# A change to a kernel

A Trainium2 kernel in Tile for eight cores. Each change is traced through the code before it is run; then its result is given, and at the end why.

## The inputs

From the reference program:

~~~python
D_MODEL = 1024
BATCH = 1
SEQ = 256
DEPTH = 2
NORM_EPS = 1e-6
CONV_WIDTH = 4
DN_HEADS = 4
DN_HEAD_DIM = 128
DN_WIDTH = DN_HEADS * DN_HEAD_DIM
DN_CHUNK = 64
MB_HEADS = 4
MB_HEAD_DIM = 128
MB_WIDTH = MB_HEADS * MB_HEAD_DIM
MB_BLOCK = 256
MB_TOP_K = 3
MB_QUERY_BLOCK = 16
MB_SCALE = MB_HEAD_DIM ** -0.5
ROPE_THETA = 500000.0
ROPE_DIMS = MB_HEAD_DIM // 4
LRU_WIDTH = 512
LRU_GROUPS = 8
LRU_GROUP_DIM = LRU_WIDTH // LRU_GROUPS
LRU_C = 8.0
N_BRANCH = 3
FFN_HIDDEN = -(-8 * D_MODEL // (3 * 256)) * 256
IN_SPLIT_WIDTHS = (DN_WIDTH, DN_WIDTH, DN_WIDTH, DN_WIDTH, DN_HEADS, DN_HEADS,
                   MB_WIDTH, MB_WIDTH, MB_WIDTH, LRU_WIDTH, LRU_WIDTH, N_BRANCH * D_MODEL)
IN_COLS = sum(IN_SPLIT_WIDTHS)
kernel_name = 'hybrid_deltanet_moba_rglru_block'
~~~

The reference program's inputs, by name, type and shape, before any split over the cores:

~~~text
x: bfloat16 [1, 256, 1024]
norm_mix: bfloat16 [2, 1024]
w_in: bfloat16 [2, 1024, 7688]
b_gate: bfloat16 [2, 3072]
dn_conv: bfloat16 [2, 4, 1536]
dn_a_log: bfloat16 [2, 4]
dn_dt_bias: bfloat16 [2, 4]
dn_norm: bfloat16 [2, 128]
dn_out: bfloat16 [2, 512, 1024]
mb_out: bfloat16 [2, 512, 1024]
lru_conv_w: bfloat16 [2, 4, 512]
lru_conv_b: bfloat16 [2, 512]
lru_w_r: bfloat16 [2, 8, 64, 64]
lru_b_r: bfloat16 [2, 512]
lru_w_i: bfloat16 [2, 8, 64, 64]
lru_b_i: bfloat16 [2, 512]
lru_lambda: bfloat16 [2, 512]
lru_out: bfloat16 [2, 512, 1024]
w_o: bfloat16 [2, 1024, 1024]
norm_ffn: bfloat16 [2, 1024]
ffn_in: bfloat16 [2, 1024, 5632]
ffn_down: bfloat16 [2, 2816, 1024]
norm_final: bfloat16 [1024]
~~~

## The kernel

This version passes the check below. Parts that the changes do not touch are left out, as marked.

~~~python
import math
import numpy as np
import ml_dtypes
import concourse.bass as bass
from concourse import mybir
BF = mybir.dt.bfloat16
F32 = mybir.dt.float32
I32 = mybir.dt.int32
A = mybir.AluOpType
F = mybir.ActivationFunctionType
AX = mybir.AxisListType
GROUP = [list(range(8))]
ALL = ("core_a", "core_b", "hbm")
T = 256
PRI = 400
TS = 260
XS = 258
EPS = 1e-6
LN_EXP = "natural_log_exp_and_others"
def input_shard_spec():
    return {
        "dn_a_log": (None, ("core_a", "core_b")),
        "dn_dt_bias": (None, ("core_a", "core_b")),
        "dn_norm": (None, "hbm"),
        "dn_out": (None, None, ALL),
        "mb_out": (None, None, ALL),
        "lru_out": (None, None, ALL),
        "w_o": (None, None, ALL),
        "lru_conv_w": (None, None, ALL),
        "lru_conv_b": (None, ALL),
        "lru_w_r": (None, ALL, None, None),
        "lru_b_r": (None, ALL),
        "lru_w_i": (None, ALL, None, None),
        "lru_b_i": (None, ALL),
        "lru_lambda": (None, ALL),
        "ffn_down": (None, ALL, None),
    }
def _tables():
    p = np.arange(128)
    same16 = (p[:, None] // 16) == (p[None, :] // 16)
# ... lines 41 to 61 left out
def kernel(tc, ins, outs):
# ... lines 63 to 70 left out
    NOSYNC = mybir.DependencyInfo(mybir.DependencyClass.NoSync, mybir.DependencyReason.DATA)
    with tc.sbuf_pool(name="w", bufs=1) as wp, tc.sbuf_pool(name="s", bufs=1) as sp, \
            tc.psum_pool(name="pp", bufs=1) as pp:
        def ps_pj():
            return pp.tile([128, 512], F32, name="pj", tag="pj", bufs=4)
        def ps_dn():
            return pp.tile([128, 512], F32, name="dn", tag="dn", bufs=4)
        last_mm = {}
        def after(i, j, why):
            tc.add_manual_dep(i.ins, j.ins.name, NOSYNC, reason=why)
        def mm(key, o, lhsT, rhs, start, stop, chain=False):
            i = nc.tensor.matmul(o, lhsT, rhs, start=start, stop=stop)
            prev = last_mm.get(id(key))
            if prev is not None and (start or chain):
                after(i, prev[1], "bank order")
            last_mm[id(key)] = (key, i)
            return i
        def group(key, o, pairs):
            n = len(pairs)
            for i, (l, r) in enumerate(pairs):
                mm(key, o, l, r, i == 0, i == n - 1)
        act = nc.scalar.activation
        ts = nc.vector.tensor_scalar
        stt = nc.vector.scalar_tensor_tensor
        tt = nc.vector.tensor_tensor
        def warm(n, behind=None):
            p = ps_dn()
            for _ in range(n):
                i = mm(p, p[:], ones[:], junkw[:], True, True)
                if behind is not None:
                    after(i, behind, "idle")
        tanhs = []
        in_set = [None]
        def ln_exp_set(behind=None):
            if in_set[0] is None or tanhs:
                i = nc.scalar.preload_act_table_set(LN_EXP)
                for j in tanhs + ([behind] if behind is not None else []):
                    after(i, j, "table set")
                tanhs.clear()
                in_set[0] = i
            return in_set[0]
        def tanh_set(*behind):
            i = nc.scalar.preload_act_table_set("exp_and_others")
            for j in behind:
                after(i, j, "table set")
            tanhs.append(i)
            return i
        def act_after(pre, *a, **k):
            i = act(*a, **k)
            after(i, pre, "table set")
            return i
        def tanh(*a, **k):
            i = act(a[0], a[1], F.Tanh, **k)
            tanhs.append(i)
            return i
        x = ins["x"]
        pre = ln_exp_set()
        ones = wp.tile([128, 128], BF, name="ones")
        nc.vector.memset(ones[:], 1.0)
        junkw = wp.tile([128, 512], BF, name="junkw")
        nc.vector.memset(junkw[:], 1.0)
        warm(14)
        xt = sp.tile([128, 2, 1024], BF, name="xt", tag="xg")
        xsrc = x[0].rearrange("(h p) d -> p h d", p=128)
        cb = wp.tile([128, 1056], BF, name="cb")
        rowA = wp.tile([64, 128], BF, name="rowA")
        rowN = wp.tile([8, 128], BF, name="rowN")
        rowB = wp.tile([32, 128], BF, name="rowB")
        adt = wp.tile([1, 4], BF, name="adt")
# ... lines 140 to 150 left out
        ident = cb[:, 0:128]
# ... lines 152 to 156 left out
        cr = wp.tile([32, 512], F32, name="cr")
# ... lines 158 to 160 left out
        phase = [0]
        def load(o, i):
            if phase[0] == 0:
                dq.dma_start(out=o, in_=i)
            else:
                held[phase[0]].append((o, i))
        def release(n, behind):
            for o, i in held[n]:
                d = dq.dma_start(out=o, in_=i)
                tc.add_manual_dep(d.ins, behind.ins.name, mybir.DependencyInfo(
                    mybir.DependencyClass.Sync, mybir.DependencyReason.DATA), reason="loads behind an exchange")
        W = []
        K0, Q0, V0, LY0, LX0, Z0, MV0, MQ0, MK0, G0 = 0, 128, 256, 384, 448, 512, 576, 640, 768, 896
        for l in range(2):
            w = {}
            win = wp.tile([128, 8, 1280], BF, name=f"win{l}")
            wab = wp.tile([128, 8, 8], BF, name=f"wab{l}")
            src = ins["w_in"][l].rearrange("(k p) c -> p k c", p=128)
            def ld(c0, n, off):
                load(win[:, :, c0:c0 + n], src[:, :, bass.ds(off, n)])
            phase[0] = l
# ... lines 182 to 197 left out
            wri = wp.tile([128, 2, 64], BF, name=f"wri{l}")
# ... lines 199 to 218 left out
            if l == 0:
                xown = wp.tile([128, 2, 128], BF, name="xown")
                load(xown[:], x[0, :, bass.ds(pid * 128, 128)].rearrange("(h p) d -> p h d", p=128))
            phase[0] = 2 * l
            wout = wp.tile([128, 2, 8, 128], BF, name=f"wout{l}")
# ... lines 224 to 226 left out
            wo = wp.tile([128, 8, 128], BF, name=f"wo{l}")
            load(wo[:], ins["w_o"][l].rearrange("(k p) d -> p k d", p=128))
            wfi = wp.tile([128, 8, 704], BF, name=f"wfi{l}")
# ... lines 230 to 232 left out
            wfd = wp.tile([128, 3, 1024], BF, name=f"wfd{l}")
# ... lines 234 to 238 left out
        nf = wp.tile([128, 256], BF, name="nf")
        nfs = ins["norm_final"].rearrange("(f c) -> f c", f=4)
        load(nf[:], nfs.unsqueeze(0).to_broadcast([32, 4, 256]))
        epsc = wp.tile([128, 1], F32, name="epsc")
        nc.vector.memset(epsc[:], EPS)
        cf = wp.tile([128, 512], F32, name="cf")
        tri2 = cf[:, 0:256]
        onesf = cf[:, 128:256]
        strict = cf[:, 256:384]
        identf = cf[:, 384:512]
# ... lines 249 to 252 left out
        grpB = wp.tile([128, 128], F32, name="grpB")
        nc.gpsimd.tensor_copy(grpB[:], cb[:, 928:1056])
        lnh = wp.tile([128, 1], F32, name="lnh")
        nc.vector.memset(lnh[:], math.log(0.5))
        tiny = wp.tile([128, 1], F32, name="tiny")
        nc.vector.memset(tiny[:], 1.0e-30)
        powc = wp.tile([128, 4], F32, name="powc")
        nc.gpsimd.memset(powc[:, 0:2], 0.5)
        nc.gpsimd.memset(powc[:, 2:4], -0.5)
        cs = sp.tile([128, 3, TS], BF, name="cs", bufs=1)
        nc.gpsimd.memset(cs[:, :, 0:4], 0.0)
        lxs = sp.tile([128, TS], BF, name="lxs", bufs=1)
        nc.gpsimd.memset(lxs[:, 0:4], 0.0)
        xs = sp.tile([128, 2, 1024], BF, name="xs", tag="xn", bufs=1)
        st0 = wp.tile([128, 8], F32, name="st0")
        act_after(pre, xs[:, 0, :], xt[:, 0, :], F.Square, accum_out=st0[:, 0:1])
        stt(out=xs[:, 1, 0:512], in0=xt[:, 1, 0:512], scalar=1.0, in1=xt[:, 1, 0:512], op0=A.mult, op1=A.mult, accum_out=st0[:, 1:2])
        act_after(pre, xs[:, 1, 512:1024], xt[:, 1, 512:1024], F.Square, accum_out=st0[:, 4:5])
        tt(out=st0[:, 1:2], in0=st0[:, 1:2], in1=st0[:, 4:5], op=A.add)
# ... lines 272 to 277 left out
        colN = wp.tile([128, 8], F32, name="colN")
        colN_i = nc.vector.tensor_copy(colN[:], pca[:, 0:8])
        after(colN_i, xs_i, "tokens first")
        xw = sp.tile([128, 8, XS], BF, name="xw")
        for k in range(0, 8, 2):
            pt = ps_pj()[:].bitcast(BF)
            for kk in range(2):
                for hh in range(2):
                    nc.tensor.transpose(pt[:, kk * 256 + hh * 128:kk * 256 + hh * 128 + 128],
                                        xs[:, hh, (k + kk) * 128:(k + kk + 1) * 128], ident)
            ts(out=xw[:, k, 0:T], in0=pt[:, 0:256], scalar1=colN[:, k:k + 1], scalar2=None, op0=A.mult)
            act(xw[:, k + 1, 0:T], pt[:, 256:512], F.Identity, scale=colN[:, k + 1:k + 2])
        pca = ps_dn()[:].bitcast(BF)
        nc.tensor.transpose(pca[:, 0:64], rowA[:], cb[0:64, 0:64])
        colA = wp.tile([128, 64], F32, name="colA")
        nc.vector.tensor_copy(colA[:], pca[:, 0:64])
        pad = ps_pj()
        mm(pad, pad[:, 0:4], ones[0:1, :], adt[:], True, True)
        dtv = wp.tile([128, 2, 2], F32, name="dtv")
        nc.vector.memset(dtv[:], 0.0)
        nc.vector.tensor_copy(dtv[:, :, 0], pad[:, 2:4])
        nea = wp.tile([128, 2], F32, name="nea")
        act_after(pre, nea[:], pad[:, 0:2], F.Exp)
        ts(out=nea[:], in0=nea[:], scalar1=-1.0, scalar2=None, op0=A.mult)
        dc = wp.tile([128, 16], F32, name="dc")
        tl = wp.tile([128, 4], F32, name="tl")
# ... lines 304 to 306 left out
        ts(out=tl[:, 2:4], in0=colA[:, 32:34], scalar1=-1.0, scalar2=0.0, op0=A.mult, op1=A.max)
        tt(out=tl[:, 0:2], in0=tl[:, 0:2], in1=tl[:, 2:4], op=A.add)
        ts(out=dc[:, 4:6], in0=tl[:, 0:2], scalar1=4.0, scalar2=None, op0=A.mult)
        ts(out=dc[:, 6:8], in0=tl[:, 0:2], scalar1=-4.0, scalar2=None, op0=A.mult)
        for l in range(2):
            w = W[l]
            diag = wp.tile([128, 12, 128], BF, name=f"diag{l}")
# ... lines 314 to 320 left out
            wab2 = wp.tile([128, 8, 2], BF, name=f"wab2{l}")
            w.update(wab2=wab2)
        def wab_pick(l):
            srcab = W[l]["wab"][:].rearrange("p k (a h) -> p k a h", a=2)[:, :, :, bass.ds(head, 1)]
            i = nc.vector.tensor_copy(W[l]["wab2"][:, :, 0:1], srcab[:, :, 0, :])
            if l == 0:
                after(i, colN_i, "tokens first")
            ts(out=W[l]["wab2"][:, :, 1:2], in0=srcab[:, :, 1, :], scalar1=-1.0, scalar2=None, op0=A.mult)
        wab_pick(0)
        colB = wp.tile([128, 32], F32, name="colB")
        def setup_late():
# ... lines 332 to 337 left out
            for l in range(2):
                ldiag = wp.tile([128, 4, 64], BF, name=f"ldiag{l}")
                for i in range(4 if l == 0 else 0):
                    c0 = 9 + 4 * l + i
                    nc.gpsimd.tensor_scalar(out=ldiag[64:128, i, :], in0=cb[64:128, 64:128], scalar1=colB[64:128, c0:c0 + 1], scalar2=1.0, op0=A.mult, op1=A.mult)
                W[l].update(ldiag=ldiag)
        xres = sp.tile([128, T], F32, name="xres")
        sel = wp.tile([128, 1024], BF, name="sel")
        def gather(dst, srct, **kw):
            with tc.collective(replica_groups=GROUP, shared_outs=[dst], sems=1) as cc:
                (r,) = cc.sems
                inc = cc.remote_dma_broadcast_einops(dst, srct, remote_sem=r, repeat="R p f -> S p R f")
                cc.wait_inc(r, inc, acquire=[dst])
        last_send = [None]
        def send_tile(xr, colw, name):
            xb = sp.tile([128, XS], BF, name=name, bufs=1)
            xsq = sp.tile([128, T], BF, name="xsq", bufs=1)
            act(xsq[:], xr[:], F.Square)
            pst = ps_dn()
            for b in range(2):
                mm(pst, pst[:, b:b + 1], xsq[:, b * 128:(b + 1) * 128], ones[:, 0:1], True, True)
            last_send[0] = last_mm[id(pst)][1]
            ts(out=xb[:, 0:T], in0=xr[:], scalar1=colw, scalar2=None, op0=A.mult)
            nc.vector.tensor_copy(xb[:, T:XS], pst[:, 0:2])
            return xb
        red = [None]
        rb_mm = [None, None]
        def rstd_of(xg):
            rc = sp.tile([128, 4], F32, name="rc", bufs=2)
            red[0] = nc.vector.tensor_reduce(out=rc[:, 0:2], in_=xg[:, :, T:XS].rearrange("p r b -> p b r"), axis=AX.X, op=A.add)
            p = ln_exp_set()
            act_after(p, rc[:, 2:4], rc[:, 0:2], F.Ln, scale=1.0 / 1024, bias=epsc[:])
            act(rc[:, 2:4], rc[:, 2:4], F.Exp, scale=-0.5)
            dg = sp.tile([128, T], F32, name="dg", bufs=1)
            ps = ps_dn()
            for b in range(2):
                ts(out=dg[:, b * 128:(b + 1) * 128], in0=identf, scalar1=rc[:, 2 + b:3 + b], scalar2=None, op0=A.mult)
                rb_mm[0] = mm(ps, ps[:, b * 128:(b + 1) * 128], onesf, dg[:, b * 128:(b + 1) * 128], True, True)
            rb = sp.tile([128, T], F32, name="rb")
            rb_mm[1] = nc.vector.tensor_copy(rb[:], ps[:, 0:T])
            return rc[:, 2:4], rb
        for l in range(2):
          with tc.manual_schedule(engines={nc.tensor.engine}):
            w = W[l]
            win = w["win"]
            diag = w["diag"]
            wab2 = w["wab2"]
            pab = ps_dn()
            pk = ps_dn()
            def ab(b, k):
                mm(pab, pab[:, 2 * b:2 * b + 2], xw[:, k, b * 128:(b + 1) * 128], wab2[:, k, :], k == 0, k == 7)
            for k in range(8):
                ab(0, k)
                if l == 0:
                    mm(pk, pk[:, 0:T], win[:, k, K0:K0 + 128], xw[:, k, 0:T], k == 0, k == 7)
            for k in range(8):
                ab(1, k)
            if l:
                group(pk, pk[:, 0:T], [(win[:, k, K0:K0 + 128], xw[:, k, 0:T]) for k in range(8)])
            if l:
                with tc.high_priority(offset=PRI):
                    rcol, rb = rstd_of(xw)
                release(2, red[0])
            else:
                rcol = rb = None
            def evac_rb(o, p):
                if rb is None:
                    return act(o, p, F.Copy)
                return tt(out=o, in0=p, in1=rb[:], op=A.mult)
            evac_i = [None]
            def evac(b, ps, n, name):
                t = sp.tile([128, 384], BF, name=f"{name}{b}", tag=f"sv{b}", bufs=4)
                if b == 0:
                    nc.vector.tensor_copy(t[:, 0:n], ps[:, 0:n])
                else:
                    evac_i[0] = act(t[:, 0:n], ps[:, 0:n], F.Copy)
                return t
            def proj(p, o, c0, src, ks):
                for k in ks:
                    mm(p, o, win[:, k, c0:c0 + 128], src[:, k, 0:T], k == 0, k == 7)
            H = slice(64, 128)
            L = slice(0, 64)
            ALLK = range(8)
            tk = sp.tile([128, 3, T], F32, name="tk", bufs=1)
            kq = sp.tile([128, 2, T], BF, name="kq", bufs=1)
            sqkq = sp.tile([128, 2, T], BF, name="sqkq", bufs=1)
            snd2 = sp.tile([128, T], BF, name="snd2", bufs=1)
            pv = ps_pj()
            proj(pv, pv[:, 0:T], V0, xw, ALLK)
            with tc.high_priority(offset=PRI):
                yab = sp.tile([128, 2, 2], F32, name="yab", bufs=1)
# ... lines 429 to 435 left out
                lab = sp.tile([128, 2, 2], F32, name="lab", bufs=1)
# ... lines 437 to 442 left out
                spl = sp.tile([128, 2, 2], F32, name="spl", bufs=1)
# ... lines 444 to 446 left out
                beta = sp.tile([128, 2], F32, name="beta", bufs=1)
                t_set = tanh_set(last_ln)
                act(beta[:], spl[:, :, 1], F.Exp, scale=-1.0)
                gcol = sp.tile([128, 2], F32, name="gcol", bufs=1)
# ... lines 451 to 453 left out
                gm = sp.tile([128, 3, 128], F32, name="gm", bufs=1)
# ... lines 455 to 473 left out
                ee = sp.tile([128, 384], F32, name="ee", bufs=1)
                after(act(ee[:], pe[:, 0:384], F.Exp), sq0, "keys first")
                ssk = sp.tile([128, 6], F32, name="ssk", bufs=1)
# ... lines 477 to 479 left out
                e16 = sp.tile([128, 2, 128], F32, name="e16", bufs=1)
                eof = sp.tile([128, 2, 128], F32, name="eof", bufs=1)
# ... lines 482 to 484 left out
                nud = sp.tile([128, 2, 128], BF, name="nud", bufs=1)
                nuo = sp.tile([128, 2, 128], BF, name="nuo", bufs=1)
                nld = sp.tile([128, 2, 128], BF, name="nld", bufs=1)
                nao = sp.tile([128, 2, 128], BF, name="nao", bufs=1)
                for b in range(2):
                    nud_i = stt(out=nud[:, b, :], in0=pks[b][:, 0:128], scalar=ssk[:, 4 + b:5 + b], in1=e16[:, b, :], op0=A.mult, op1=A.mult)
            if l:
                xn = sp.tile([128, 8, T], BF, name="xn", tag="xn", bufs=1)
                for k in range(8):
                    nc.gpsimd.tensor_tensor(out=xn[:, k, :], in0=xw[:, k, 0:T], in1=rb[:], op=A.mult)
            else:
                xn = xw
            plx = ps_pj()
            proj(plx, plx[:, 0:T], LY0, xw, ALLK)
            ly = lxs[L, 4:TS]
            evac_rb(cs[:, 2, 4:TS], pv[:, 0:T])
            group(pv, pv[:, T:2 * T], [(diag[:, 8 + j, :], cs[:, 2, 1 + j:1 + j + T]) for j in range(4)])
            after(tanh(tk[:, 2, :], pv[:, T:2 * T], scale=0.5), sq0, "keys first")
            vs = sp.tile([128, T], BF, name="vs", bufs=1)
            stt(out=vs[:], in0=tk[:, 2, :], scalar=1.0, in1=pv[:, T:2 * T], op0=A.add, op1=A.mult)
            evac_rb(lxs[:, 4:TS], plx[:, 0:T])
            with tc.high_priority(offset=PRI):
                nrm = sp.tile([128, 2], F32, name="nrm", bufs=1)
# ... lines 508 to 518 left out
                dpos = sp.tile([128, 2], F32, name="dpos", bufs=1)
# ... lines 520 to 561 left out
            qk = sp.tile([128, 2, T], BF, name="qk", bufs=1)
            act(qk[:].rearrange("p a t -> p (a t)"), pmq[:], F.Copy)
            group(plx, plx[H, T:2 * T], [(w["ldiag"][H, j, :], lxs[H, 1 + j:1 + j + T]) for j in range(4)])
            xc = sp.tile([128, T], BF, name="xc", bufs=1)
            act(xc[H, :], plx[H, T:2 * T], F.Identity, bias=colB[H, 17 + l:18 + l])
            gy = sp.tile([128, 2, T], F32, name="gy", bufs=1)
# ... lines 568 to 579 left out
            vb = sp.tile([128, 2, 128], BF, name="vb", bufs=1)
# ... lines 581 to 586 left out
            r2 = sp.tile([32, 2, T], F32, name="r2", bufs=1)
            nc.gpsimd.tensor_tensor(out=r2[:], in0=qk[0:32], in1=cosT.unsqueeze(1).to_broadcast([32, 2, T]), op=A.mult)
            r1 = sp.tile([32, 2, T], F32, name="r1", bufs=1)
# ... lines 590 to 606 left out
            tr = sp.tile([128, 2, T], F32, name="tr", bufs=1)
            tanh(tr[H, 0, :], pri[H, 0:T], scale=0.5, bias=dc[H, l:l + 1])
            tanh(tr[H, 1, :], pri[H, T:2 * T], scale=0.5, bias=dc[H, 2 + l:3 + l])
            la = sp.tile([128, 4, T], F32, name="la", bufs=1)
# ... lines 611 to 614 left out
            ui = sp.tile([128, T], F32, name="ui", bufs=1)
# ... lines 616 to 629 left out
            sm = sp.tile([128, 384], F32, name="sm", bufs=1)
            mx = sp.tile([128, 6], F32, name="mx", bufs=1)
            sc = 128 ** -0.5
            pn = sp.tile([128, 384], BF, name="pn", bufs=1)
# ... lines 634 to 647 left out
            with tc.high_priority(offset=PRI):
                for b in range(2):
# ... lines 650 to 653 left out
                    s7.append(evac(b, ps, 256, "s7"))
            pzm = ps_pj()
            zm = sp.tile([128, 2, 128], BF, name="zm", bufs=1)
            def zproj(b, ks):
                for k in ks:
                    mm(pzm, pzm[:, b * 128:(b + 1) * 128], xn[:, k, b * 128:(b + 1) * 128], win[:, k, Z0:Z0 + 128], k == 0, k == 7)
            zproj(0, ALLK)
            zproj(1, ALLK)
            act(zm[:].rearrange("p a t -> p (a t)"), pzm[:, 0:256], F.Copy)
            tz = sp.tile([128, 2, 64], F32, name="tz", bufs=1)
            tanh(tz[:], zm[:, :, 0:64], scale=0.5)
            zg = sp.tile([128, 2, 64], F32, name="zg", bufs=1)
            stt(out=zg[:], in0=tz[:], scalar=1.0, in1=zm[:, :, 0:64], op0=A.add, op1=A.mult)
            m0 = sp.tile([128, 512], BF, name="m0", bufs=1)
            m1 = sp.tile([128, 256], BF, name="m1", bufs=1)
# ... lines 669 to 685 left out
            hs = sp.tile([128, T], F32, name="hs", bufs=1)
            nc.vector.tensor_tensor_scan(hs[H, :], la[H, 0, :], ui[H, :], 0.0, op0=A.mult, op1=A.add)
            stt(out=snd2[H, :], in0=gy[H, 0, :], scalar=0.5, in1=hs[H, :], op0=A.mult, op1=A.mult)
            tg = sp.tile([128, 3, T], BF, name="tg", bufs=1)
            pgs = {}
            def gate(b, ks=ALLK):
                if b not in pgs:
                    pgs[b] = ps_pj()
                proj(pgs[b], pgs[b][:, 0:T], G0 + 128 * b, xn, ks)
            with tc.high_priority(offset=PRI):
# ... lines 696 to 698 left out
                rv = sp.tile([128, 128], BF, name="rv", bufs=1)
                tt(out=rv[:], in0=vb[:, 1, :], in1=ps[:, 0:128], op=A.subtract)
            gate(1, range(4))
            with tc.high_priority(offset=PRI):
                ps2 = ps_dn()
                group(ps2, ps2[:, 0:128], [(t22, m1[:, 128:256])])
                mt = sp.tile([128, 128], BF, name="mt", bufs=1)
# ... lines 706 to 715 left out
            eq = sp.tile([128, 2], F32, name="eq", bufs=1)
# ... lines 717 to 720 left out
            pT = sp.tile([128, 384], BF, name="pT", bufs=1)
# ... lines 722 to 726 left out
            with tc.high_priority(offset=PRI):
                ssq = sp.tile([128, 6], F32, name="ssq", bufs=1)
                jk = sp.tile([128, 2, 128], BF, name="jk", bufs=1)
# ... lines 730 to 734 left out
                og = sp.tile([128, 2, 64], BF, name="og", bufs=1)
# ... lines 736 to 738 left out
            with tc.high_priority(offset=PRI):
# ... lines 740 to 742 left out
                snd = sp.tile([64, T], BF, name="snd", bufs=1)
# ... lines 744 to 752 left out
            ml = sp.tile([128, 8, T], BF, name="ml", tag="ml", bufs=1)
            dn8 = sp.tile([64, 8, T], BF, name="dn8", bufs=1)
            with tc.collective(replica_groups=GROUP, shared_outs=[ml[:], dn8[:]], sems=2) as cc:
                ra, rd = cc.sems
                inca = cc.remote_dma_broadcast_einops(ml[:], snd2[:], remote_sem=ra, repeat="R p f -> S p R f")
                incd = cc.remote_dma_broadcast_einops(dn8[:], snd[:], remote_sem=rd, repeat="R p f -> S p R f")
                cc.wait_inc(ra, inca, acquire=[ml[:]])
                cc.wait_inc(rd, incd, acquire=[dn8[:]])
            wout = w["wout"]
            mix = sp.tile([128, T], BF, name="mix", bufs=1)
            tmpm = sp.tile([128, T], BF, name="tmpm", bufs=2)
# ... lines 764 to 766 left out
            pyl = ps_pj()
            group(pyl, pyl[:, 0:T], [(wout[64:128, 1, s, :], ml[64:128, s, :]) for s in range(8)])
            stt(out=tmpm[:], in0=tg[:, 2, :], scalar=1.0, in1=pyl[:, 0:T], op0=A.add, op1=A.mult)
            tt(out=mix[:], in0=mix[:], in1=tmpm[:], op=A.add)
            pyd = ps_pj()
            group(pyd, pyd[:, 0:T], [(wout[0:64, 0, s, :], dn8[:, s, :]) for s in range(8)])
            tmpm = sp.tile([128, T], BF, name="tmpm", bufs=2)
            stt(out=tmpm[:], in0=tg[:, 0, :], scalar=1.0, in1=pyd[:, 0:T], op0=A.add, op1=A.mult)
            mixb = sp.tile([128, T], BF, name="mixb", bufs=1)
            warm(12, last_mm[id(pyd)][1])
            mixi = tt(out=mixb[:], in0=mix[:], in1=tmpm[:], op=A.add)
            if l == 0:
                after(nc.vector.memset(sel[:], 0.0), mixi, "later")
                ts(out=sel[:, bass.ds(pid * 128, 128)], in0=ident, scalar1=2.0, scalar2=None, op0=A.mult)
                for i in range(12):
                    c0 = 8 + 8 * (i // 4) + 4 + i % 4
                    after(ts(out=W[1]["diag"][:, i, :], in0=ident, scalar1=colA[:, c0:c0 + 1], scalar2=None, op0=A.mult), mixi, "later")
                for i in range(4):
                    after(ts(out=W[1]["ldiag"][64:128, i, :], in0=cb[64:128, 64:128], scalar1=colB[64:128, 13 + i:14 + i], scalar2=None, op0=A.mult), mixi, "later")
                wab_pick(1)
            mg = sp.tile([128, 8, T], BF, name="mg", tag="mg", bufs=1)
            gather(mg[:], mixb[:])
            pwo = ps_pj()
            group(pwo, pwo[:, 0:T], [(w["wo"][:, k, :], mg[:, k, :]) for k in range(8)])
            xm = sp.tile([128, T], F32, name="xm")
            stt(out=xm[:], in0=pwo[:, 0:T], scalar=0.5, in1=xres[:], op0=A.mult, op1=A.add)
            xmb = send_tile(xm, colB[:, l:l + 1], "xmb")
            pds = [ps_pj() for _ in range(4)]
            if l:
                xhi = sp.tile([128, T], BF, name="xhi", bufs=1)
                nc.gpsimd.tensor_copy(xhi[:], xm[:])
                xlo = sp.tile([128, T], BF, name="xlo", bufs=1)
                nc.gpsimd.tensor_tensor(out=xlo[:], in0=xm[:], in1=xhi[:], op=A.subtract)
                for i in range(4):
                    tb = slice(i // 2, T, 2)
                    db = slice(i % 2 * 512, i % 2 * 512 + 512)
                    mm(pds[i], pds[i][:], xhi[:, tb], sel[:, db], True, False)
                    mm(pds[i], pds[i][:], xlo[:, tb], sel[:, db], False, False)
            warm(2 if l else 11, last_send[0])
            xg = sp.tile([128, 8, XS], BF, name="xg", tag="xg")
            gather(xg[:], xmb[:])
            pfs = []
            ms = (128, 128, 96)
            def ffn_in(j, i, ks):
                m = ms[j]
                if ks[0] == 0:
                    pfs.append(ps_dn())
                p = pfs[2 * j + i]
                for k in ks:
                    mm(p, p[0:m, 0:T], w["wfi"][:, k, i * 352 + j * 128:i * 352 + j * 128 + m], xg[:, k, 0:T], k == 0, k == 7)
            ffn_in(0, 0, range(8))
            ffn_in(0, 1, range(2))
            with tc.high_priority(offset=PRI):
                _, rf = rstd_of(xg)
            if l == 0:
                release(1, red[0])
            ffn_in(0, 1, range(2, 8))
            at = sp.tile([128, 3, T], BF, name="at", bufs=1)
            wfd = w["wfd"]
            part = sp.tile([128, 8 * T], BF, name="part", tag="xn", bufs=1)
# ... lines 827 to 829 left out
            for j, m in enumerate(ms):
                yy = sp.tile([128, 2, T], F32, name="yy", bufs=2)
                tf = sp.tile([128, T], F32, name="tf", bufs=2)
# ... lines 833 to 835 left out
                if j < 2:
                    nc.gpsimd.tensor_tensor(out=yy[0:m, 1, :], in0=yy[0:m, 1, :], in1=yy[0:m, 0, :], op=A.mult)
                else:
                    tt(out=yy[0:m, 1, :], in0=yy[0:m, 1, :], in1=yy[0:m, 0, :], op=A.mult)
                stt(out=at[0:m, j, :], in0=tf[0:m], scalar=1.0, in1=yy[0:m, 1, :], op0=A.add, op1=A.mult)
            for j, m in enumerate(ms):
                for i in range(4):
                    if l:
                        tb = slice(i // 2, T, 2)
                        db = slice(i % 2 * 512, i % 2 * 512 + 512)
                        mm(pds[i], pds[i][:], at[0:m, j, tb], wfd[0:m, j, db], False, j == 2)
                    else:
                        for h in range(2):
                            sl = 2 * i + h
                            mm(pds[i], pds[i][:, h * T:(h + 1) * T], wfd[0:m, j, sl * 128:(sl + 1) * 128], at[0:m, j, :], j == 0 and h == 0, j == 2 and h == 1, True)
            for i in range(4):
                if i % 2 == 0:
                    nc.vector.tensor_copy(part[:, i * 512:(i + 1) * 512], pds[i][:])
                else:
                    act(part[:, i * 512:(i + 1) * 512], pds[i][:], F.Copy)
            warm(9, last_mm[id(pds[3])][1])
            if l == 0:
                rec = sp.tile([128, 8, T], BF, name="rec", tag="ml", bufs=1)
                with tc.collective(replica_groups=GROUP, shared_outs=[rec[:]], sems=1) as cc:
                    (r,) = cc.sems
                    inc = cc.remote_dma_broadcast_einops(rec[:], part[:].rearrange("p (s f) -> p s f", s=8), remote_sem=r, rearrange="R p S f -> S p R f")
                    cc.wait_inc(r, inc, acquire=[rec[:]])
                psum = ps_pj()
                group(psum, psum[:, 0:T], [(ident, rec[:, s, :]) for s in range(8)])
                xres = sp.tile([128, T], F32, name="xres")
                stt(out=xres[:], in0=psum[:, 0:T], scalar=0.5, in1=xm[:], op0=A.mult, op1=A.add)
                xrb = send_tile(xres, colB[:, 2:3], "xrb")
                warm(9, last_send[0])
                xw = sp.tile([128, 8, XS], BF, name="xw")
                gather(xw[:], xrb[:])
            else:
                rec = sp.tile([128, 8, T], BF, name="rec", tag="ml", bufs=1)
                with tc.collective(replica_groups=GROUP, shared_outs=[rec[:]], sems=1) as cc:
                    (r,) = cc.sems
                    inc = cc.remote_dma_broadcast_einops(rec[:], part[:].rearrange("p (h d) -> p h d", h=2), remote_sem=r,
                                                         rearrange="R (S a) h (f1 f2) -> S (a h f1) R f2",
                                                         sizes={"f1": 4, "h": 2, "a": 16})
                    cc.wait_inc(r, inc, acquire=[rec[:]])
                psum = ps_pj()
                group(psum, psum[:, 0:T], [(ident, rec[:, s, :]) for s in range(8)])
                ssq = sp.tile([128, 2], F32, name="ssf", bufs=1)
                junk2 = sp.tile([128, T], F32, name="junk2", bufs=1)
# ... lines 883 to 887 left out
                fin = sp.tile([128, T], BF, name="fin", bufs=1)
                nc.vector.scalar_tensor_tensor(out=fin[:], in0=psum[:, 0:T], scalar=ssq[:, 1:2], in1=nf[:], op0=A.mult, op1=A.mult)
                fg = sp.tile([128, 8, T], BF, name="fg", tag="mg", bufs=1)
                ov = out.rearrange("b (R q) (f1 f2) -> b (q f1) R f2", q=32, f1=4)
                with tc.collective(replica_groups=GROUP, shared_outs=[fg[0:64], fg[64:128]], sems=2) as cc:
# ... lines 893 to 896 left out
                    for hh in range(2):
                        cc.wait_inc(cc.sems[hh], incs[hh], acquire=[fg[hh * 64:hh * 64 + 64]])
                for hh in range(2):
                    (nc.sync if hh == 0 else nc.scalar).dma_start(out=ov[0, hh * 64:hh * 64 + 64], in_=fg[hh * 64:hh * 64 + 64, :, :])
~~~

## The check

Each version is built for the chip and then run in the instruction-level simulator with its race detector on. The run must end, and the outputs must be finite and agree with the reference within bounds. A version can fail by a data race, a semaphore race, a deadlock, NaN or inf, wrong values, a read of memory that it has not written, or a refusal by the build. The simulator fills memory that was never written with NaN and refuses most reads of bytes that still belong to an earlier tile. Tile gives a tile its slot at its first write; tiles of one tag take their slots in the order in which the code first writes them, while other ready work may be reordered; a deadlock over slots is found when the kernel is built. The race detector takes semaphore waits and drains, with what follows from them, as order. Queue order serves between TensorE's matmuls and transposes, except in the row-tile case below; on another engine it does not order a compute instruction's write after an earlier compute instruction's read, whatever the distance. It also counts as data races, when nothing orders them, two engines on one PSUM bank and 32-partition quadrant, reads included; two matmuls from different row tiles of one tiling mode into one bank and quadrant; and two Pool instructions in which different Q7 cores both read or both write the same 16 partitions, the cores being counted from each operand's start partition. A wait on an engine's compute instruction covers its earlier compute instructions. Most reads of SBUF or PSUM bytes last written under another tensor's name are refused, padding included.

## Change 1, to the kernel above

~~~diff
--- before.py
+++ after.py
@@ -14,7 +14,7 @@
 T = 256
 PRI = 400
 TS = 260
-XS = 258
+HX = 130
 EPS = 1e-6
 LN_EXP = "natural_log_exp_and_others"
 def input_shard_spec():
@@ -93,6 +93,8 @@
         ts = nc.vector.tensor_scalar
         stt = nc.vector.scalar_tensor_tensor
         tt = nc.vector.tensor_tensor
+        def halves(a):
+            return a.rearrange("p (h t) -> p h t", h=2)
         def warm(n, behind=None):
             p = ps_dn()
             for _ in range(n):
@@ -278,15 +280,15 @@
         colN = wp.tile([128, 8], F32, name="colN")
         colN_i = nc.vector.tensor_copy(colN[:], pca[:, 0:8])
         after(colN_i, xs_i, "tokens first")
-        xw = sp.tile([128, 8, XS], BF, name="xw")
+        xw = sp.tile([128, 2, 8, HX], BF, name="xw")
         for k in range(0, 8, 2):
             pt = ps_pj()[:].bitcast(BF)
             for kk in range(2):
                 for hh in range(2):
                     nc.tensor.transpose(pt[:, kk * 256 + hh * 128:kk * 256 + hh * 128 + 128],
                                         xs[:, hh, (k + kk) * 128:(k + kk + 1) * 128], ident)
-            ts(out=xw[:, k, 0:T], in0=pt[:, 0:256], scalar1=colN[:, k:k + 1], scalar2=None, op0=A.mult)
-            act(xw[:, k + 1, 0:T], pt[:, 256:512], F.Identity, scale=colN[:, k + 1:k + 2])
+            ts(out=xw[:, :, k, 0:128], in0=halves(pt[:, 0:256]), scalar1=colN[:, k:k + 1], scalar2=None, op0=A.mult)
+            act(xw[:, :, k + 1, 0:128], halves(pt[:, 256:512]), F.Identity, scale=colN[:, k + 1:k + 2])
         pca = ps_dn()[:].bitcast(BF)
         nc.tensor.transpose(pca[:, 0:64], rowA[:], cb[0:64, 0:64])
         colA = wp.tile([128, 64], F32, name="colA")
@@ -343,39 +345,38 @@
                 W[l].update(ldiag=ldiag)
         xres = sp.tile([128, T], F32, name="xres")
         sel = wp.tile([128, 1024], BF, name="sel")
-        def gather(dst, srct, **kw):
-            with tc.collective(replica_groups=GROUP, shared_outs=[dst], sems=1) as cc:
-                (r,) = cc.sems
-                inc = cc.remote_dma_broadcast_einops(dst, srct, remote_sem=r, repeat="R p f -> S p R f")
-                cc.wait_inc(r, inc, acquire=[dst])
-        last_send = [None]
-        def send_tile(xr, colw, name):
-            xb = sp.tile([128, XS], BF, name=name, bufs=1)
-            xsq = sp.tile([128, T], BF, name="xsq", bufs=1)
-            act(xsq[:], xr[:], F.Square)
+        def exchange(dst, src):
+            with tc.collective(replica_groups=GROUP, shared_outs=[dst[:, 0], dst[:, 1]], sems=2) as cc:
+                incs = [cc.remote_dma_broadcast_einops(dst[:, h], src[h], remote_sem=cc.sems[h], repeat="R p f -> S p R f") for h in range(2)]
+                for h in range(2):
+                    cc.wait_inc(cc.sems[h], incs[h], acquire=[dst[:, h]])
+        xsend = []
+        for i in range(3):
+            t = wp.tile([128, 2, HX], BF, name=f"xsend{i}")
+            nc.gpsimd.memset(t[:, :, 128:HX], 0.0)
+            xsend.append(t)
+        def send_half(h, xr, colw, xb):
+            xsq = sp.tile([128, 128], BF, name="xsq", bufs=2)
+            c = slice(h * 128, h * 128 + 128)
+            act(xsq[:], xr[:, c], F.Square)
             pst = ps_dn()
-            for b in range(2):
-                mm(pst, pst[:, b:b + 1], xsq[:, b * 128:(b + 1) * 128], ones[:, 0:1], True, True)
-            last_send[0] = last_mm[id(pst)][1]
-            ts(out=xb[:, 0:T], in0=xr[:], scalar1=colw, scalar2=None, op0=A.mult)
-            nc.vector.tensor_copy(xb[:, T:XS], pst[:, 0:2])
-            return xb
+            mm(pst, pst[:, 0:1], xsq[:], ones[:, 0:1], True, True)
+            ts(out=xb[:, h, 0:128], in0=xr[:, c], scalar1=colw, scalar2=None, op0=A.mult)
+            nc.vector.tensor_copy(xb[:, h, 128:129], pst[:, 0:1])
         red = [None]
         rb_mm = [None, None]
-        def rstd_of(xg):
-            rc = sp.tile([128, 4], F32, name="rc", bufs=2)
-            red[0] = nc.vector.tensor_reduce(out=rc[:, 0:2], in_=xg[:, :, T:XS].rearrange("p r b -> p b r"), axis=AX.X, op=A.add)
+        def rstd_tiles():
+            return sp.tile([128, 6], F32, name="rc", bufs=2), sp.tile([128, T], F32, name="rb")
+        def rstd_half(h, xg, rc, rb):
+            red[0] = nc.vector.tensor_reduce(out=rc[:, h:h + 1], in_=xg[:, h, :, 128], axis=AX.X, op=A.add)
             p = ln_exp_set()
-            act_after(p, rc[:, 2:4], rc[:, 0:2], F.Ln, scale=1.0 / 1024, bias=epsc[:])
-            act(rc[:, 2:4], rc[:, 2:4], F.Exp, scale=-0.5)
-            dg = sp.tile([128, T], F32, name="dg", bufs=1)
+            act_after(p, rc[:, 4 + h:5 + h], rc[:, h:h + 1], F.Ln, scale=1.0 / 1024, bias=epsc[:])
+            act(rc[:, 2 + h:3 + h], rc[:, 4 + h:5 + h], F.Exp, scale=-0.5)
+            dg = sp.tile([128, 128], F32, name="dg", bufs=2)
             ps = ps_dn()
-            for b in range(2):
-                ts(out=dg[:, b * 128:(b + 1) * 128], in0=identf, scalar1=rc[:, 2 + b:3 + b], scalar2=None, op0=A.mult)
-                rb_mm[0] = mm(ps, ps[:, b * 128:(b + 1) * 128], onesf, dg[:, b * 128:(b + 1) * 128], True, True)
-            rb = sp.tile([128, T], F32, name="rb")
-            rb_mm[1] = nc.vector.tensor_copy(rb[:], ps[:, 0:T])
-            return rc[:, 2:4], rb
+            ts(out=dg[:], in0=identf, scalar1=rc[:, 2 + h:3 + h], scalar2=None, op0=A.mult)
+            mm(ps, ps[:, 0:128], onesf, dg[:], True, True)
+            rb_mm[1] = nc.vector.tensor_copy(rb[:, h * 128:h * 128 + 128], ps[:, 0:128])
         for l in range(2):
           with tc.manual_schedule(engines={nc.tensor.engine}):
             w = W[l]
@@ -385,21 +386,25 @@
             pab = ps_dn()
             pk = ps_dn()
             def ab(b, k):
-                mm(pab, pab[:, 2 * b:2 * b + 2], xw[:, k, b * 128:(b + 1) * 128], wab2[:, k, :], k == 0, k == 7)
-            for k in range(8):
-                ab(0, k)
-                if l == 0:
-                    mm(pk, pk[:, 0:T], win[:, k, K0:K0 + 128], xw[:, k, 0:T], k == 0, k == 7)
-            for k in range(8):
-                ab(1, k)
-            if l:
-                group(pk, pk[:, 0:T], [(win[:, k, K0:K0 + 128], xw[:, k, 0:T]) for k in range(8)])
-            if l:
+                mm(pab, pab[:, 2 * b:2 * b + 2], xw[:, b, k, 0:128], wab2[:, k, :], k == 0, k == 7)
+            if l == 0:
+                for k in range(8):
+                    ab(0, k)
+                    mm(pk, halves(pk[:, 0:T]), win[:, k, K0:K0 + 128], xw[:, :, k, 0:128], k == 0, k == 7)
+                for k in range(8):
+                    ab(1, k)
+                rcol = rb = None
+            else:
+                for b in range(2):
+                    for k in range(8):
+                        ab(b, k)
+                    group(pk, pk[:, b * 128:b * 128 + 128], [(win[:, k, K0:K0 + 128], xw[:, b, k, 0:128]) for k in range(8)])
+                rc, rb = rstd_tiles()
                 with tc.high_priority(offset=PRI):
-                    rcol, rb = rstd_of(xw)
+                    for b in range(2):
+                        rstd_half(b, xw, rc, rb)
+                rcol = rc[:, 2:4]
                 release(2, red[0])
-            else:
-                rcol = rb = None
             def evac_rb(o, p):
                 if rb is None:
                     return act(o, p, F.Copy)
@@ -414,7 +419,10 @@
                 return t
             def proj(p, o, c0, src, ks):
                 for k in ks:
-                    mm(p, o, win[:, k, c0:c0 + 128], src[:, k, 0:T], k == 0, k == 7)
+                    if len(src.shape) == 4:
+                        mm(p, halves(o), win[:, k, c0:c0 + 128], src[:, :, k, 0:128], k == 0, k == 7)
+                    else:
+                        mm(p, o, win[:, k, c0:c0 + 128], src[:, k, :], k == 0, k == 7)
             H = slice(64, 128)
             L = slice(0, 64)
             ALLK = range(8)
@@ -491,7 +499,7 @@
             if l:
                 xn = sp.tile([128, 8, T], BF, name="xn", tag="xn", bufs=1)
                 for k in range(8):
-                    nc.gpsimd.tensor_tensor(out=xn[:, k, :], in0=xw[:, k, 0:T], in1=rb[:], op=A.mult)
+                    nc.gpsimd.tensor_tensor(out=halves(xn[:, k, :]), in0=xw[:, :, k, 0:128], in1=halves(rb[:]), op=A.mult)
             else:
                 xn = xw
             plx = ps_pj()
@@ -656,7 +664,7 @@
             zm = sp.tile([128, 2, 128], BF, name="zm", bufs=1)
             def zproj(b, ks):
                 for k in ks:
-                    mm(pzm, pzm[:, b * 128:(b + 1) * 128], xn[:, k, b * 128:(b + 1) * 128], win[:, k, Z0:Z0 + 128], k == 0, k == 7)
+                    mm(pzm, pzm[:, b * 128:(b + 1) * 128], xn[:, k, b * 128:(b + 1) * 128] if l else xn[:, b, k, 0:128], win[:, k, Z0:Z0 + 128], k == 0, k == 7)
             zproj(0, ALLK)
             zproj(1, ALLK)
             act(zm[:].rearrange("p a t -> p (a t)"), pzm[:, 0:256], F.Copy)
@@ -768,13 +776,18 @@
             group(pyl, pyl[:, 0:T], [(wout[64:128, 1, s, :], ml[64:128, s, :]) for s in range(8)])
             stt(out=tmpm[:], in0=tg[:, 2, :], scalar=1.0, in1=pyl[:, 0:T], op0=A.add, op1=A.mult)
             tt(out=mix[:], in0=mix[:], in1=tmpm[:], op=A.add)
-            pyd = ps_pj()
-            group(pyd, pyd[:, 0:T], [(wout[0:64, 0, s, :], dn8[:, s, :]) for s in range(8)])
             tmpm = sp.tile([128, T], BF, name="tmpm", bufs=2)
-            stt(out=tmpm[:], in0=tg[:, 0, :], scalar=1.0, in1=pyd[:, 0:T], op0=A.add, op1=A.mult)
             mixb = sp.tile([128, T], BF, name="mixb", bufs=1)
-            warm(12, last_mm[id(pyd)][1])
-            mixi = tt(out=mixb[:], in0=mix[:], in1=tmpm[:], op=A.add)
+            mg = sp.tile([128, 2, 8, 128], BF, name="mg", tag="mg", bufs=1)
+            pyds = [ps_pj(), ps_pj()]
+            for h in range(2):
+                c = slice(h * 128, h * 128 + 128)
+                group(pyds[h], pyds[h][:, 0:128], [(wout[0:64, 0, s, :], dn8[:, s, c]) for s in range(8)])
+            for h in range(2):
+                c = slice(h * 128, h * 128 + 128)
+                stt(out=tmpm[:, c], in0=tg[:, 0, c], scalar=1.0, in1=pyds[h][:, 0:128], op0=A.add, op1=A.mult)
+                mixi = tt(out=mixb[:, c], in0=mix[:, c], in1=tmpm[:, c], op=A.add)
+            warm(10)
             if l == 0:
                 after(nc.vector.memset(sel[:], 0.0), mixi, "later")
                 ts(out=sel[:, bass.ds(pid * 128, 128)], in0=ident, scalar1=2.0, scalar2=None, op0=A.mult)
@@ -784,27 +797,30 @@
                 for i in range(4):
                     after(ts(out=W[1]["ldiag"][64:128, i, :], in0=cb[64:128, 64:128], scalar1=colB[64:128, 13 + i:14 + i], scalar2=None, op0=A.mult), mixi, "later")
                 wab_pick(1)
-            mg = sp.tile([128, 8, T], BF, name="mg", tag="mg", bufs=1)
-            gather(mg[:], mixb[:])
-            pwo = ps_pj()
-            group(pwo, pwo[:, 0:T], [(w["wo"][:, k, :], mg[:, k, :]) for k in range(8)])
+            exchange(mg, [mixb[:, 0:128], mixb[:, 128:256]])
+            pwos = [ps_pj(), ps_pj()]
             xm = sp.tile([128, T], F32, name="xm")
-            stt(out=xm[:], in0=pwo[:, 0:T], scalar=0.5, in1=xres[:], op0=A.mult, op1=A.add)
-            xmb = send_tile(xm, colB[:, l:l + 1], "xmb")
+            for h in range(2):
+                group(pwos[h], pwos[h][:, 0:128], [(w["wo"][:, k, :], mg[:, h, k, :]) for k in range(8)])
+            for h in range(2):
+                c = slice(h * 128, h * 128 + 128)
+                stt(out=xm[:, c], in0=pwos[h][:, 0:128], scalar=0.5, in1=xres[:, c], op0=A.mult, op1=A.add)
+                send_half(h, xm, colB[:, l:l + 1], xsend[l])
             pds = [ps_pj() for _ in range(4)]
+            def toks(a, i):
+                return a.rearrange("p (S h a) -> p h S a", h=2, a=16)[:, i // 2]
             if l:
                 xhi = sp.tile([128, T], BF, name="xhi", bufs=1)
                 nc.gpsimd.tensor_copy(xhi[:], xm[:])
                 xlo = sp.tile([128, T], BF, name="xlo", bufs=1)
                 nc.gpsimd.tensor_tensor(out=xlo[:], in0=xm[:], in1=xhi[:], op=A.subtract)
                 for i in range(4):
-                    tb = slice(i // 2, T, 2)
-                    db = slice(i % 2 * 512, i % 2 * 512 + 512)
-                    mm(pds[i], pds[i][:], xhi[:, tb], sel[:, db], True, False)
-                    mm(pds[i], pds[i][:], xlo[:, tb], sel[:, db], False, False)
-            warm(2 if l else 11, last_send[0])
-            xg = sp.tile([128, 8, XS], BF, name="xg", tag="xg")
-            gather(xg[:], xmb[:])
+                    mm(pds[i], pds[i][:], toks(xhi[:], i), sel[:, i % 2 * 512:i % 2 * 512 + 512], True, False)
+                for i in range(4):
+                    mm(pds[i], pds[i][:], toks(xlo[:], i), sel[:, i % 2 * 512:i % 2 * 512 + 512], False, False)
+            warm(1 if l else 9)
+            xg = sp.tile([128, 2, 8, HX], BF, name="xg", tag="xg")
+            exchange(xg, [xsend[l][:, 0], xsend[l][:, 1]])
             pfs = []
             ms = (128, 128, 96)
             def ffn_in(j, i, ks):
@@ -813,11 +829,16 @@
                     pfs.append(ps_dn())
                 p = pfs[2 * j + i]
                 for k in ks:
-                    mm(p, p[0:m, 0:T], w["wfi"][:, k, i * 352 + j * 128:i * 352 + j * 128 + m], xg[:, k, 0:T], k == 0, k == 7)
-            ffn_in(0, 0, range(8))
+                    mm(p, halves(p[0:m, 0:T]), w["wfi"][:, k, i * 352 + j * 128:i * 352 + j * 128 + m], xg[:, :, k, 0:128], k == 0, k == 7)
+            pfs.append(ps_dn())
+            for h in range(2):
+                group(pfs[0], pfs[0][:, h * 128:h * 128 + 128], [(w["wfi"][:, k, 0:128], xg[:, h, k, 0:128]) for k in range(8)])
+            rc, rf = rstd_tiles()
+            with tc.high_priority(offset=PRI):
+                rstd_half(0, xg, rc, rf)
             ffn_in(0, 1, range(2))
             with tc.high_priority(offset=PRI):
-                _, rf = rstd_of(xg)
+                rstd_half(1, xg, rc, rf)
             if l == 0:
                 release(1, red[0])
             ffn_in(0, 1, range(2, 8))
@@ -838,44 +859,49 @@
                 else:
                     tt(out=yy[0:m, 1, :], in0=yy[0:m, 1, :], in1=yy[0:m, 0, :], op=A.mult)
                 stt(out=at[0:m, j, :], in0=tf[0:m], scalar=1.0, in1=yy[0:m, 1, :], op0=A.add, op1=A.mult)
-            for j, m in enumerate(ms):
+            def down(j, i):
+                m = ms[j]
+                if l:
+                    mm(pds[i], pds[i][:], toks(at[0:m, j, :], i), wfd[0:m, j, i % 2 * 512:i % 2 * 512 + 512], False, j == 2)
+                    return
+                for q in range(4):
+                    sl = i % 2 * 4 + q
+                    mm(pds[i], pds[i][:, q * 128:(q + 1) * 128], wfd[0:m, j, sl * 128:(sl + 1) * 128], at[0:m, j, i // 2 * 128:i // 2 * 128 + 128], j == 0 and q == 0, j == 2 and q == 3, True)
+            for j in range(2):
                 for i in range(4):
-                    if l:
-                        tb = slice(i // 2, T, 2)
-                        db = slice(i % 2 * 512, i % 2 * 512 + 512)
-                        mm(pds[i], pds[i][:], at[0:m, j, tb], wfd[0:m, j, db], False, j == 2)
-                    else:
-                        for h in range(2):
-                            sl = 2 * i + h
-                            mm(pds[i], pds[i][:, h * T:(h + 1) * T], wfd[0:m, j, sl * 128:(sl + 1) * 128], at[0:m, j, :], j == 0 and h == 0, j == 2 and h == 1, True)
+                    down(j, i)
             for i in range(4):
+                down(2, i)
                 if i % 2 == 0:
                     nc.vector.tensor_copy(part[:, i * 512:(i + 1) * 512], pds[i][:])
                 else:
                     act(part[:, i * 512:(i + 1) * 512], pds[i][:], F.Copy)
-            warm(9, last_mm[id(pds[3])][1])
-            if l == 0:
-                rec = sp.tile([128, 8, T], BF, name="rec", tag="ml", bufs=1)
-                with tc.collective(replica_groups=GROUP, shared_outs=[rec[:]], sems=1) as cc:
-                    (r,) = cc.sems
-                    inc = cc.remote_dma_broadcast_einops(rec[:], part[:].rearrange("p (s f) -> p s f", s=8), remote_sem=r, rearrange="R p S f -> S p R f")
-                    cc.wait_inc(r, inc, acquire=[rec[:]])
-                psum = ps_pj()
-                group(psum, psum[:, 0:T], [(ident, rec[:, s, :]) for s in range(8)])
+            warm(8)
+            if l == 0:
+                rec = sp.tile([128, 2, 8, 128], BF, name="rec", tag="ml", bufs=1)
+                with tc.collective(replica_groups=GROUP, shared_outs=[rec[:, 0], rec[:, 1]], sems=2) as cc:
+                    incs = [cc.remote_dma_broadcast_einops(rec[:, h], part[:, h * 1024:(h + 1) * 1024].rearrange("p (s f) -> p s f", s=8),
+                                                           remote_sem=cc.sems[h], rearrange="R p S f -> S p R f") for h in range(2)]
+                    for h in range(2):
+                        cc.wait_inc(cc.sems[h], incs[h], acquire=[rec[:, h]])
+                psums = [ps_pj(), ps_pj()]
                 xres = sp.tile([128, T], F32, name="xres")
-                stt(out=xres[:], in0=psum[:, 0:T], scalar=0.5, in1=xm[:], op0=A.mult, op1=A.add)
-                xrb = send_tile(xres, colB[:, 2:3], "xrb")
-                warm(9, last_send[0])
-                xw = sp.tile([128, 8, XS], BF, name="xw")
-                gather(xw[:], xrb[:])
+                for h in range(2):
+                    group(psums[h], psums[h][:, 0:128], [(ident, rec[:, h, s, :]) for s in range(8)])
+                for h in range(2):
+                    c = slice(h * 128, h * 128 + 128)
+                    stt(out=xres[:, c], in0=psums[h][:, 0:128], scalar=0.5, in1=xm[:, c], op0=A.mult, op1=A.add)
+                    send_half(h, xres, colB[:, 2:3], xsend[2])
+                warm(8)
+                xw = sp.tile([128, 2, 8, HX], BF, name="xw")
+                exchange(xw, [xsend[2][:, 0], xsend[2][:, 1]])
             else:
                 rec = sp.tile([128, 8, T], BF, name="rec", tag="ml", bufs=1)
-                with tc.collective(replica_groups=GROUP, shared_outs=[rec[:]], sems=1) as cc:
-                    (r,) = cc.sems
-                    inc = cc.remote_dma_broadcast_einops(rec[:], part[:].rearrange("p (h d) -> p h d", h=2), remote_sem=r,
-                                                         rearrange="R (S a) h (f1 f2) -> S (a h f1) R f2",
-                                                         sizes={"f1": 4, "h": 2, "a": 16})
-                    cc.wait_inc(r, inc, acquire=[rec[:]])
+                with tc.collective(replica_groups=GROUP, shared_outs=[rec[0:64], rec[64:128]], sems=2) as cc:
+                    incs = [cc.remote_dma_broadcast_einops(rec[h * 64:h * 64 + 64], part[:, h * 1024:(h + 1) * 1024], remote_sem=cc.sems[h],
+                                                           rearrange="R (S a) (f1 f2) -> S (a f1) R f2", sizes={"f1": 4, "a": 16}) for h in range(2)]
+                    for h in range(2):
+                        cc.wait_inc(cc.sems[h], incs[h], acquire=[rec[h * 64:h * 64 + 64]])
                 psum = ps_pj()
                 group(psum, psum[:, 0:T], [(ident, rec[:, s, :]) for s in range(8)])
                 ssq = sp.tile([128, 2], F32, name="ssf", bufs=1)
~~~

### Trace

1. Hunks in the diff's order.
- `XS` becomes `HX = 130`; `halves` views 256 columns as [2, 128].
- `xw` becomes [128, 2, 8, 130]; its setup writers change.
- `gather` and `send_tile` become `exchange` (two semaphores) and `send_half`. Three `xsend` tiles are added to pool `w`. `rstd_of` becomes `rstd_tiles` and `rstd_half`; `xsq` and `dg` halve with bufs=2.
- Layer head: `pab`, `pk` and the rstd move to half-token operands. `proj`, the `xn` build and `zproj` are re-indexed.
- `pyds`, `pwos` and `psums` take two pj banks each in place of one; `mg` and, at l = 0, `rec` gain a half axis.
- `toks` replaces the stride-2 token pick; `down` reorders the last FFN product. `rec` uses two semaphores in both layers.

2. First `xw`. `ts(out=xw[:, :, k, 0:128], in0=halves(pt[:, 0:256])...)` and its ACT partner cover k = 0..7, both halves, columns 0..127. Are columns 128 and 129, unwritten at l = 0, ever read? The printed readers are `ab` (`xw[:, b, k, 0:128]`), the pk matmul, `proj` (`src[:, :, k, 0:128]`) and `zproj` (`xn[:, b, k, 0:128]`). All stop at 128, and `rstd_half` on `xw` runs only in the `else` for l = 1. No unwritten column is read.

3. `xsend`. Pool memsets columns 128:130 of both halves; `send_half` then writes 0:128 and 128:129. All 130 columns of a half are written under the same name before `exchange` reads `xsend[l][:, h]`. Uses are [0] at l = 0, [2] at the end of l = 0, [1] at l = 1, so no tile is reused. Column 128 starts at byte 256 (second half 516), a legal bf16 address. The receiver reads `xg[:, h, :, 128]`, eight values that the remote write supplies.

4. `rstd_half`. For h = 0, `rc[:, 0:1]` is reduced, Ln goes to column 4, Exp to column 2; h = 1 uses 1, 5, 3. `rcol = rc[:, 2:4]` and both halves of `rb` are complete after the two calls. Could a Tanh table sit between the halves? The second `ln_exp_set()` finds `tanhs` empty and returns the same preload, and the printed code creates no tanh between the calls. The layer's next `tanh_set(last_ln)` comes after them; whatever lies in the left-out FFN lines comes after h = 1 in the code too.

5. l = 1 head. `pk` takes two groups on one bank: columns 0:128, then 128:256 with a fresh start. The second start clears bits, not data, as the Trainium skill's PSUM page states, and the first group has finished all eight k. Order on TensorE is fixed by `manual_schedule`. At l = 0 the single pk group writes a [2, 128] view of 256 columns, the same count as its moving operand.

6. dn slots (four). At l = 1: pab, pk, ps(h=0), ps(h=1) fill all four. Can the next dn tile wait for ever? Each `ps` is freed by its `rb` copy. `pk` can be scaled once `rb` exists and `pab` once `rcol` exists, and both rstd matmuls precede the next dn tile on TensorE. No reader printed needs a later dn matmul. In the FFN the order is warm, pfs0, ps0, pfs1, ps1, pfs2. pfs2 needs at worst the slot of pfs0, whose evacuation needs `rf`, complete after ps1, which is earlier in the queue. No cycle forms.

7. `pfs` indices. The explicit `pfs.append(ps_dn())` makes index 0; `ffn_in(0, 1, range(2))` has `ks[0] == 0` and appends index 1 = 2*0+1. `range(2, 8)` appends nothing. Indices stay aligned.

8. pj slots (four). First writes run pyl, pyd0, pyd1, pwo0, pwo1, pds0..3. pyd tiles are freed by the `tmpm` operations and pwo tiles by the `xm` operations; both precede pds. At l = 1 all four pds hold slots from the `xhi` matmuls to the `part` copies, and the FFN's printed `pfs` and `ps` tiles use dn only. `psum` comes after the copies. At l = 0 pds are first written in `down`, and `psums` after their copies. This drains.

9. Row tiles and banks. `wout[0:64...]` with `dn8` goes into separate banks pyd0 and pyd1; `pyl` uses rows 64..127 in its own bank. A reused bank passes through a reader on another engine, and that reader's wait orders the two row tiles. DVE reading pwo0 while TensorE writes pwo1 concerns different banks.

10. `down` at l = 0. For i = 0, q = 0..3 give sl 0..3 with tokens 0:128; i = 1 gives sl 4..7; i = 2, 3 repeat with tokens 128:256. Start is set only at j = 0, q = 0. It clears the bank's bits in all four quadrants; q = 1..3 find clear bits and overwrite, and j = 1, 2 accumulate. `chain` keeps the order. `part` column i*512 + q*128 equals h*1024 + sl*128, which is exactly what `part[:, h * 1024:(h + 1) * 1024]` with s = 8 sends. `rec[:, h, s, :]` is then summed into token half h, and `xres[:, c]` matches.

11. `toks` at l = 1. 256 = 8 * 2 * 16, so `[:, i // 2]` selects tokens 32S + 16h + a, placed on output partition 16S + a. `part` holds h*1024 + d. The exchange `R (S a) (f1 f2) -> S (a f1) R f2` delivers partition h*64 + 4a + f1 = 4(16h + a) + f1, that is q*4 + f1 with q the token inside the core's 32. This equals the layout of `ov` and of `nf`. The former stride-2 pick reached q = 2a + h with (a h f1), the same destination. `xhi`, `xlo` and `at` share `toks`, so residual and product line up.

12. Legality of that stationary operand: partitions on dim 0, then 8 steps of 32 and 16 of 1. The Trainium skill's SBUF page describes later dims as element steps along the partition, so the form is encodable. Whether the builder accepts a three-dimensional stationary tile is not shown; it is a residual risk, not a finding.

13. `exchange`. Both sends are issued, each on its own semaphore, and each wait acquires its own half. That is the shape of the existing `ml`/`dn8` collective. Is `mixb` or `xsend` half 1 sent before it is written? Its DVE writers precede the send in the code and Tile tracks the dependence. Semaphores asked for rise from 13 to 20 in total, small beside the 256 on the core, of which some are reserved.

14. Removed waits. The `warm` calls lose their `behind` edge, which only positioned idle matmuls; TensorE order is manual and warm banks are read by nobody. `last_send` and `gather` have no printed users left. `rb_mm[0]` is no longer assigned; any reader of it is in left-out lines and is not guessed at.

15. Shared tags. `rec` and `mg` keep 4096 bytes per partition; `xg` and `xw` grow by 32 bytes each; `xsend` adds 1560 while `xmb` and `xrb` (1032) go. `xsq` and `dg` keep their totals. Growth is small. `xn` on Pool starts every operand at partition 0, so each core stays on its own partitions.

16. Weighing. No certain or possible fault was found. The riskiest new access is the `toks` permutation, closed by `"R (S a) (f1 f2) -> S (a f1) R f2"` with halves at h*64. The remaining doubts are builder acceptance of multi-dimensional matmul operands and unseen users of renamed state. The forecast is a pass.

Verdict before the run: it passes the check (chance of passing: 76 in 100).

### Result

The version was refused by the build.

~~~text
AssertionError: matmul: the stationary operand (lhsT) lowers to [[256, 128], [32, 8], [1, 16]], which must be a [K, M] pattern with exactly one free dimension (got 3 dims including the partition dim); slice or rearrange lhsT so its free dims merge (the compiler back end: "RHS AP can only have one free dimension")
~~~

## Trying a fix

The message refuses an lhsT of [[256, 128], [32, 8], [1, 16]]: 128 partitions, then 8 blocks 32 elements apart of 16 adjacent ones. Sixteen steps of 1 do not reach 32, so the two free dims cannot merge. That is `toks(xhi[:], i)`, the first such matmul at l = 1; step 12 left its acceptance open. The changed `toks` replaced the stride-2 slice, one free dim. `toks(xlo[:], i)` and `toks(at[0:m, j, :], i)` repeat the slip. The repair must supply 128 tokens in one free dim, in order 16S + a for half h. Restoring stride 2 would put token 2a + h where the split `rec` exchange and `ov` expect 16h + a. Packing the tokens where `xhi`, `xlo` and `at` are written leaves the exchange alone.

~~~diff
--- before.py
+++ after.py
@@ -808,15 +808,21 @@
                 send_half(h, xm, colB[:, l:l + 1], xsend[l])
             pds = [ps_pj() for _ in range(4)]
-            def toks(a, i):
-                return a.rearrange("p (S h a) -> p h S a", h=2, a=16)[:, i // 2]
+            def toks(a, h):
+                return a.rearrange("p (S h a) -> p h S a", h=2, a=16)[:, h]
+            def packed(a):
+                return a.rearrange("p (S a) -> p S a", a=16)
             if l:
                 xhi = sp.tile([128, T], BF, name="xhi", bufs=1)
-                nc.gpsimd.tensor_copy(xhi[:], xm[:])
+                for h in range(2):
+                    c = slice(h * 128, h * 128 + 128)
+                    nc.gpsimd.tensor_copy(packed(xhi[:, c]), toks(xm[:], h))
                 xlo = sp.tile([128, T], BF, name="xlo", bufs=1)
-                nc.gpsimd.tensor_tensor(out=xlo[:], in0=xm[:], in1=xhi[:], op=A.subtract)
+                for h in range(2):
+                    c = slice(h * 128, h * 128 + 128)
+                    nc.gpsimd.tensor_tensor(out=packed(xlo[:, c]), in0=toks(xm[:], h), in1=packed(xhi[:, c]), op=A.subtract)
                 for i in range(4):
-                    mm(pds[i], pds[i][:], toks(xhi[:], i), sel[:, i % 2 * 512:i % 2 * 512 + 512], True, False)
+                    mm(pds[i], pds[i][:], xhi[:, i // 2 * 128:i // 2 * 128 + 128], sel[:, i % 2 * 512:i % 2 * 512 + 512], True, False)
                 for i in range(4):
-                    mm(pds[i], pds[i][:], toks(xlo[:], i), sel[:, i % 2 * 512:i % 2 * 512 + 512], False, False)
+                    mm(pds[i], pds[i][:], xlo[:, i // 2 * 128:i // 2 * 128 + 128], sel[:, i % 2 * 512:i % 2 * 512 + 512], False, False)
             warm(1 if l else 9)
             xg = sp.tile([128, 2, 8, HX], BF, name="xg", tag="xg")
@@ -859,9 +865,13 @@
                 else:
                     tt(out=yy[0:m, 1, :], in0=yy[0:m, 1, :], in1=yy[0:m, 0, :], op=A.mult)
-                stt(out=at[0:m, j, :], in0=tf[0:m], scalar=1.0, in1=yy[0:m, 1, :], op0=A.add, op1=A.mult)
+                if l:
+                    for h in range(2):
+                        stt(out=packed(at[0:m, j, h * 128:h * 128 + 128]), in0=toks(tf[0:m], h), scalar=1.0, in1=toks(yy[0:m, 1, :], h), op0=A.add, op1=A.mult)
+                else:
+                    stt(out=at[0:m, j, :], in0=tf[0:m], scalar=1.0, in1=yy[0:m, 1, :], op0=A.add, op1=A.mult)
             def down(j, i):
                 m = ms[j]
                 if l:
-                    mm(pds[i], pds[i][:], toks(at[0:m, j, :], i), wfd[0:m, j, i % 2 * 512:i % 2 * 512 + 512], False, j == 2)
+                    mm(pds[i], pds[i][:], at[0:m, j, i // 2 * 128:i // 2 * 128 + 128], wfd[0:m, j, i % 2 * 512:i % 2 * 512 + 512], False, j == 2)
                     return
                 for q in range(4):
~~~

All three stationary operands become 128 adjacent elements, still in the order 16S + a, so `rec` and `ov` keep their layout. The permutation now sits in Pool and DVE operands with two free dims, at unchanged start partitions and with no added space. The build stopped at l = 1, so the later `down`, the two-semaphore `rec` exchange, slot scheduling and the races are still unproven; those hidden parts are the main risk. Chance of passing: 77 in 100.

The patched version passed the check.

The run confirms that the build accepts the packed `xhi`, `xlo` and `at` operands and that the later exchange and outputs check out; it was not made on a chip. The patch cures the fault for the check and keeps the half-token exchanges. It gives up single writes at l = 1: the `xhi` and `xlo` writes and each of the three `at` writes become two. No hunk was tested alone.

## Why change 1 failed

The rule comes from the message: a stationary operand takes exactly one free dimension, so its step and count pairs must merge. Before the change, `slice(i // 2, T, 2)` was a single dimension of 128 elements at step 2, and that protected the same matmuls.

The permutation is harmless in the writers, since Pool and DVE operands were accepted here with two free dims. At l = 0 the plain `at` write can stay, because `down` takes contiguous 128-token slices there.

On a chip. The build refuses this version, so no program exists and nothing reaches a chip.

The trace in hindsight. Step 12 went wrong in its weighing. It saw the pattern exactly, "8 steps of 32 and 16 of 1", then called the form "encodable" from the SBUF page and left builder acceptance as "a residual risk, not a finding". That page is about how engines address operands; that a later dim steps along the partition does not show that the builder takes two of them in `lhsT`.

The printed code offered a contrast. Every other `lhsT` in view has one free dimension: `win[:, k, c0:c0 + 128]`, `xw[:, b, k, 0:128]`, and `xhi[:, tb]` before the change. In the matmuls, the views made by `halves` stand only as the output, and slices with two free dims such as `xw[:, :, k, 0:128]` only as the moving operand.

Step 16 then named `toks` the riskiest access and closed it with the exchange layout, which proves values and not legality. It kept the builder's acceptance as a doubt, yet forecast a pass.

The arithmetic of step 11 was right; the patched version keeps that token order.

To carry over. When a change permutes a matmul's stationary operand by a rearranged view, write out its step and count pairs and check that the free dims merge into one; a pattern accepted as output or moving operand does not show that it is accepted as `lhsT`.
